# A change to a kernel

A Trainium2 kernel in Tile. Each change is traced through the code before it is run; then its result is given, and at the end why.

## The inputs

From the reference program:

~~~python
D_MODEL = 2048
BATCH = 1
SEQ = 512
DEPTH = 1
CTX_LEN = 256
GRID_W = 64
HEAD_DIM = 128
DA_HEADS = 8
DA_HALF = HEAD_DIM // 2
MLA_HEADS = 8
MLA_NOPE = 128
MLA_ROPE = 64
MLA_V = 128
Q_RANK = 384
KV_RANK = 256
ROPE_DIM = 64
ROPE_BASE = 10000.0
D_FF = 5632
CONV_W = 3
N_MOD = 6
EPS = 1e-6
Q_BLOCK = 128
DA_WIDTH = DA_HEADS * HEAD_DIM
MLA_WIDTH = MLA_HEADS * MLA_V
MIX_WIDTH = DA_WIDTH + MLA_WIDTH
MLA_QK = MLA_NOPE + MLA_ROPE
IN_WIDTH = 3 * DA_WIDTH + Q_RANK + KV_RANK + MLA_ROPE
DA_SCALE = 1.0 / math.sqrt(DA_HALF)
MLA_SCALE = 1.0 / math.sqrt(MLA_QK)
kernel_name = "hybrid_diffattn_mla_convffn_dit_layer"
_drawn_inputs = setup_inputs
def setup_inputs(seed: int = 0) -> dict:
    key = jax.random.key(seed)
    ks = jax.random.split(key, 24)
    f32 = jnp.float32
    def nrm(k, shape, fan_in, gain=1.0):
        return (gain * fan_in ** -0.5) * jax.random.normal(k, shape, f32)
    def gain(k, shape):
        return 1.0 + 0.05 * jax.random.normal(k, shape, f32)
    L = DEPTH
    return {
        "x": jax.random.normal(ks[0], (BATCH, SEQ, D_MODEL), f32),
        "c": jax.random.normal(ks[1], (BATCH, D_MODEL), f32),
        "ctx": jax.random.normal(ks[2], (BATCH, CTX_LEN, D_MODEL), f32),
        "c_ctx": jax.random.normal(ks[3], (D_MODEL,), f32),
        "w_ada": nrm(ks[4], (L, D_MODEL, N_MOD * D_MODEL), D_MODEL, 0.5),
        "b_ada": 0.02 * jax.random.normal(ks[5], (L, N_MOD * D_MODEL), f32),
        "norm1_w": gain(ks[6], (L, D_MODEL)),
        "w_in": nrm(ks[7], (L, D_MODEL, IN_WIDTH), D_MODEL),
        "q_norm_w": gain(ks[8], (L, Q_RANK)),
        "kv_norm_w": gain(ks[9], (L, KV_RANK)),
        "w_uq": nrm(ks[10], (L, Q_RANK, MLA_HEADS * MLA_QK), Q_RANK),
        "w_ukv": nrm(ks[11], (L, KV_RANK, MLA_HEADS * (MLA_NOPE + MLA_V)), KV_RANK),
        "lambda_q1": 0.1 * jax.random.normal(ks[12], (L, DA_HALF), f32),
        "lambda_k1": 0.1 * jax.random.normal(ks[13], (L, DA_HALF), f32),
        "lambda_q2": 0.1 * jax.random.normal(ks[14], (L, DA_HALF), f32),
        "lambda_k2": 0.1 * jax.random.normal(ks[15], (L, DA_HALF), f32),
        "subln_w": gain(ks[16], (L, HEAD_DIM)),
        "w_o": nrm(ks[17], (L, MIX_WIDTH, D_MODEL), MIX_WIDTH),
        "norm2_w": gain(ks[18], (L, D_MODEL)),
        "w_up": nrm(ks[19], (L, D_MODEL, 2 * D_FF), D_MODEL),
        "conv_w": nrm(ks[20], (L, CONV_W, D_FF), CONV_W),
        "conv_b": 0.02 * jax.random.normal(ks[21], (L, D_FF), f32),
        "w_down": nrm(ks[22], (L, D_FF, D_MODEL), D_FF),
        "final_w": gain(ks[23], (D_MODEL,)),
    }
def setup_inputs(seed=0):
    import zlib
    import numpy as np
    out = dict(_drawn_inputs(seed))
    spreads = {}
    factors = {'norm1_w': 8.0,
     'q_norm_w': 8.0,
     'kv_norm_w': 8.0,
     'w_uq': 3.329,
     'lambda_q1': 7.862,
     'lambda_k1': 3.184,
     'lambda_q2': 64.0,
     'lambda_k2': 7.039,
     'subln_w': 6.104,
     'norm2_w': 3.615,
     'conv_b': 8.0}
    for name, (base, spread) in spreads.items():
        noise = np.random.default_rng([zlib.crc32(name.encode()), seed]).standard_normal(out[name].shape)
        drawn = base * np.exp(spread * noise) if base else spread * noise
        out[name] = __import__('jax').numpy.asarray(drawn.astype(out[name].dtype))
    for name, factor in factors.items():
        out[name] = (out[name] * factor).astype(out[name].dtype)
    return out
~~~

## The kernel

This version passes the check below. Parts that the changes do not touch are left out, as marked.

~~~python
import math
from contextlib import ExitStack
import concourse.bass as bass
import concourse.tile as tile
from concourse import mybir
from concourse.masks import make_identity
from concourse._compat import with_exitstack
F32 = mybir.dt.float32
F32R = mybir.dt.float32r
BF16 = mybir.dt.bfloat16
AF = mybir.ActivationFunctionType
ALU = mybir.AluOpType
AX = mybir.AxisListType
PSUM = bass.MemoryType.PSUM
P = 128
D = 2048
KT = D // P
T = 512
C = 256
TT = T + C
GRID_W = 64
NH = 8
# ... lines 23 to 27 left out
DA_SCALE = 1.0 / math.sqrt(64)
MLA_SCALE = 1.0 / math.sqrt(192)
NKEY = TT // P
NQT = T // P
# ... lines 32 to 44 left out
def layer_kernel(ctx: ExitStack, tc: tile.TileContext, small, rope, c_row, cc_row, x_t, ctx_t, ada, ada_k,
                 w_g0, w_f, w_v, w_uqn, w_uqr, w_ukv, w_o, w_up0, w_up, w_dn, out_t):
    nc = tc.nc
    pe, ve, sc, gp = nc.tensor, nc.vector, nc.scalar, nc.gpsimd
    cst = ctx.enter_context(tc.tile_pool(name="cst", bufs=1))
    dram = ctx.enter_context(tc.tile_pool(name="dram", bufs=1, space=bass.MemoryType.DRAM))
    ps_s = tc.alloc_tile_pool(name="ps_s", bufs=2, space=PSUM)
    ps_b = tc.alloc_tile_pool(name="ps_b", bufs=4, space=PSUM)
    n = [0]
    def nm(s):
        n[0] += 1
        return f"{s}{n[0]}"
    def s_tile():
        return ps_s.tile([P, 1024], F32, tag="s", name=nm("s"))
    nb = [4]
    def b_tile(tag="b", bufs=None):
        return ps_b.tile([P, 512], F32, tag=tag, name=nm(tag), bufs=bufs or nb[0])
    def split(dst_h, dst_l, src, scale=None):
        if scale is None:
            sc.copy(dst_h, src)
            ve.tensor_tensor(dst_l, src, dst_h.bitcast(F32), op=ALU.subtract)
        else:
            sc.mul(dst_h, src, scale)
            ve.scalar_tensor_tensor(out=dst_l, in0=src, scalar=scale, in1=dst_h.bitcast(F32),
                                    op0=ALU.mult, op1=ALU.subtract)
    def wblock(src, cols=1024, pool=None):
        pool, full = (pool, cols) if pool else (wp, 1024)
        raw = pool.tile([P, full], F32, tag="wr", name=nm("wr"), bufs=3 if full == 1024 else 2)
        nc.sync.dma_start(raw[:, :cols], src)
        hi = pool.tile([P, full], F32R, tag="wh", name=nm("wh"), bufs=3)
        lo = pool.tile([P, full], F32R, tag="wl", name=nm("wl"), bufs=3)
        split(hi[:, :cols], lo[:, :cols], raw[:, :cols])
        return hi, lo
    def split_tiles(pool, tags, shape, bufs, src, scale=None):
        hl = [pool.tile(shape, F32R, tag=g, name=nm(g), bufs=bufs) for g in tags]
        split(hl[0], hl[1], src, scale)
        return hl
    def mm3(out, st, mv, start, stop, skip=False):
        kw = {"skip_group_check": True} if skip else {}
        pe.matmul(out, st[0], mv[0], start=start, stop=False, **kw)
        pe.matmul(out, st[0], mv[1], start=False, stop=False, **kw)
        pe.matmul(out, st[1], mv[0], start=False, stop=stop, **kw)
    sm = ctx.enter_context(tc.tile_pool(name="sm", bufs=1))
    sm.tile([P, 88], F32, name="edge")
    rim = ctx.enter_context(tc.tile_pool(name="rim", bufs=1, side="right"))
    rim.tile([P, 120], F32, name="rim")
    rp = tc.alloc_tile_pool(name="rp", bufs=1, side="right")
    ropet = rp.tile([P, 2, T], F32, name="ropet")
    smt = cst.tile([P, NSMALL], F32, name="smt")
    nc.sync.dma_start(smt, small)
    def col(name, j=0):
        o = OFF[name] + j
# ... lines 97 to 103 stand in the diff
    modx = cst.tile([P, 96], F32, name="modx")
    modc = cst.tile([P, 16], F32, name="modc")
    a1 = cst.tile([P, 2 * KT], F32, name="a1")
    b1 = cst.tile([P, KT], F32, name="b1")
    a2 = cst.tile([P, KT], F32, name="a2")
    neglam = cst.tile([P, 1], F32, name="neglam")
    subs = cst.tile([P, 1], F32, name="subs")
    silu_c = dram.tile([1, D], F32, name="silu_c")
    q0_d = dram.tile([2, P, T], F32, name="q0_d")
    cq_d = [dram.tile([2, P, T], F32, name=f"cq_d{i}") for i in range(3)]
    ckv_d = [dram.tile([2, P, TT], F32, name=f"ckv_d{i}") for i in range(2)]
    x1_d = [dram.tile([P, T], F32, name=f"x1_d{i}") for i in range(KT)]
    o_d = [dram.tile([P, T], F32, name=f"o_d{h}") for h in range(NH)]
    kr_d = dram.tile([2, P, TT], F32, name="kr_d")
    k_d = [dram.tile([2, P, TT], F32, name=f"k_d{h}") for h in range(NH)]
    v_d = [dram.tile([4, P, 2, NKEY, P], F32, name=f"v_d{i}") for i in range(2)]
    def apply_rope(out, ps, tmp):
        t2 = tmp()
        ve.tensor_tensor(out, ps, ropet[:, 0, :], op=ALU.mult)
        ve.stream_shuffle(t2, ps, mask=[i ^ 16 for i in range(32)])
        ve.tensor_tensor(t2, t2, ropet[:, 1, :], op=ALU.mult)
        ve.tensor_tensor(out, out, t2, op=ALU.add)
    def exp_ln_tables():
        tc.keep_in_program_order(sc.preload_act_table_set("natural_log_exp_and_others"))
    def rstd(out, ssq, dim, t1, t2):
        sc.activation(out, ssq, AF.Ln, bias=epst, scale=1.0 / dim)
        sc.activation(out, out, AF.Exp, scale=-0.5)
        ve.tensor_scalar(out=t1, in0=ssq, scalar1=1.0 / dim, scalar2=EPS, op0=ALU.mult, op1=ALU.add)
        ve.scalar_tensor_tensor(out=t2, in0=out, scalar=-0.5, in1=out, op0=ALU.mult, op1=ALU.mult)
        ve.tensor_tensor(t2, t2, t1, op=ALU.mult)
        ve.scalar_tensor_tensor(out=out, in0=t2, scalar=1.5, in1=out, op0=ALU.add, op1=ALU.mult)
    def gemv(pool, j, srcs, bufs=2):
        w = pool.tile([P, D], F32, tag="ada", name=nm("ada"), bufs=bufs)
        nc.sync.dma_start(w, ada[j])
        for i, (vec, dst) in enumerate(srcs):
# ... lines 139 to 141 left out
    ap_ = tc.alloc_tile_pool(name="ap", bufs=32, side="right")
    def a2k(dt=F32):
        return ap_.tile([P, 512], dt, tag="a2k", name=nm("a2k"))
# ... lines 145 to 147 left out
    st = tc.alloc_tile_pool(name="st", bufs=1, reuse_waits="tile")
# ... lines 149 to 156 left out
    ve.tensor_scalar(out=b1, in0=smt[:, OFF["b_ada"] + 16:OFF["b_ada"] + 32], scalar1=1.0, scalar2=None, op0=ALU.add)
# ... lines 158 to 166 left out
    def scales(u, ws=None):
        ws = ws or columns(u)
# ... lines 169 to 174 left out
        ws = []
# ... lines 176 to 181 left out
        ws = []
        for hf in range(2):
# ... lines 184 to 189 left out
        for hf, w in enumerate(ws):
# ... lines 191 to 194 left out
        ws = rows(kt)
        dst = [m[:, kt:kt + 1] for m in (modx, modc)]
# ... lines 197 to 200 left out
        wt = st.tile([P, KT, P], F32, tag="wt", name=nm("wt"), bufs=1)
# ... lines 202 to 209 left out
    with tc.manual_schedule(engines={mybir.EngineType.PE, mybir.EngineType.Activation, mybir.EngineType.DVE,
                                     mybir.EngineType.SP}):
# ... lines 212 to 214 left out
        for kt in range(KT):
# ... lines 216 to 233 left out
        for kt in range(KT):
# ... lines 235 to 248 left out
        for c0, c1 in ((0, T), (T, TT)):
# ... lines 250 to 272 left out
        ve.tensor_tensor_reduce(out=lt, in0=smt[:, o:o + 64], in1=smt[:, o + 64:o + 128], op0=ALU.mult,
                                op1=ALU.add, scale=1.0, scalar=0.0, accum_out=ls[:, i:i + 1])
    tc.keep_in_program_order(sc.activation(ls, ls, AF.Exp))
    ve.tensor_tensor(neglam, ls[:, 1:2], ls[:, 0:1], op=ALU.subtract)
    ve.tensor_scalar(out=neglam, in0=neglam, scalar1=-LAMBDA_INIT, scalar2=None, op0=ALU.add)
    ve.tensor_scalar(out=subs, in0=col("sub"), scalar1=1.0 - LAMBDA_INIT, scalar2=None, op0=ALU.mult)
    hx, hc = [], []
# ... lines 280 to 282 left out
    for kt in range(KT):
# ... lines 284 to 300 left out
        wh, wl = g0w[kt]
# ... lines 302 to 307 left out
    wp = ctx.enter_context(tc.tile_pool(name="wp", bufs=3, reuse_waits="tile"))
# ... lines 309 to 311 left out
    wready = []
# ... lines 313 to 322 left out
    kv = tc.alloc_tile_pool(name="kv", bufs=1, reuse_waits="tile")
    kvs = tc.alloc_tile_pool(name="kvs", bufs=2, reuse_waits="tile")
# ... lines 325 to 327 left out
    def next_gemv(pool, count):
        for _ in range(count):
            j = next(gv, None)
            if j is not None:
                gemv(pool, j, [(cb, modx)])
    lo, hi = slice(0, 64), slice(64, 128)
    def rtmp():
        return kv.tile([P, T], F32, tag="rt", name=nm("rt"), bufs=2)
# ... lines 336 to 338 left out
        kh, kl = (kvs.tile([P, TT], F32R, tag=g, name=nm(g)) for g in ("kh", "kl"))
# ... lines 340 to 345 left out
    def stacked_queries(pool, q, scale, bufs=2):
        qs = [pool.tile([P, T], F32R, tag=f"qs{i}", name=nm("qs"), bufs=bufs) for i in range(2)]
        for i, (r, o) in enumerate(((lo, hi), (hi, lo))):
            sc.mul(qs[i][r], q[r], scale)
            ve.scalar_tensor_tensor(out=qs[i][o], in0=q[r], scalar=scale, in1=qs[i][r].bitcast(F32),
                                    op0=ALU.mult, op1=ALU.subtract)
        return qs
# ... lines 353 to 361 left out
        t2 = kv.tile([P, TT], F32, tag="nq", name=nm("n2"), bufs=1)
# ... lines 363 to 365 left out
            hl = [kvs.tile([P, TT], F32R, tag=g, name=nm(g))[:, :width] for g in ("kh", "kl")]
            split(hl[0], hl[1], t)
            put(dst[i], hl)
    ckv = []
# ... lines 370 to 379 left out
    def feature(lat, ctxo):
        for hf in range(2):
            wh, wl = next_block()
            for j in range(8):
                kt = hf * 8 + j
                w = (wh[:, j * P:(j + 1) * P], wl[:, j * P:(j + 1) * P])
                mm3(lat, w, hx[kt], kt == 0, kt == KT - 1)
                if ctxo is not None:
                    mm3(ctxo, w, hc[kt], kt == 0, kt == KT - 1)
        ahead(2)
    latent_norm(ckv, TT, KVR, "kvn", ckv_d)
    for f in range(7):
        lat, co = b_tile(), s_tile()
# ... lines 393 to 395 left out
    cq = []
    for i in range(3):
        lat = b_tile()
# ... lines 399 to 403 left out
    latent_norm(cq, T, QR, "qn", cq_d)
    for half in range(2):
        s0, s1, b0, b1_ = s_tile(), s_tile(), b_tile(), b_tile()
        vo = [s0[:, :512], s0[:, 512:], s1[:, :512], s1[:, 512:], b0, b1_]
        for kb in range(8):
            wh, wl = next_block()
            for j in range(2):
                kt = kb * 2 + j
                w = (wh[:, j * 512:(j + 1) * 512], wl[:, j * 512:(j + 1) * 512])
                for t in range(NKEY):
                    src, o = (hx[kt], t * P) if t < 4 else (hc[kt], (t - 4) * P)
                    mm3(vo[t], (src[0][:, o:o + P], src[1][:, o:o + P]), w, kt == 0, kt == KT - 1)
            next_gemv(kv, 1 if (half * 8 + kb) % 3 else 2)
        ahead(2)
        for t in range(NKEY):
            for i, g in enumerate(split_tiles(kvs, ("kh", "kl"), [P, 4, P], 2, vo[t].rearrange("p (h d) -> p h d", h=4))):
                (nc.sync, gp)[half].dma_start(v_d[half][:, :, i, t].rearrange("h p d -> p h d"), g.bitcast(F32))
    kvs.release()
    kv.release()
# ... lines 423 to 592 stand in the diff
        else:
            q = pool.tile([P, T], F32, tag="sq", name=nm("sq"), bufs=2)[:, :x.shape[1]]
            sc.square(q, x)
            gp.tensor_tensor(out=ss, in0=ss, in1=q, op=ALU.add)
    for dt in range(KT):
        ve.scalar_tensor_tensor(out=a2[:, dt:dt + 1], in0=modx[:, 64 + dt:65 + dt], scalar=1.0,
                                in1=col("n2", dt), op0=ALU.add, op1=ALU.mult)
    db = sm.tile([P, 8], F32, name="db")
    ve.tensor_tensor(db, modx[:, 56:64], modx[:, 48:56], op=ALU.add)
    HT = T // 2
    h0, h1 = slice(0, HT), slice(HT, T)
    halves = (h0, h1)
    x1, ss = [], wo.tile([P, T], F32, name="ss")
    gv = iter([80 + i for i in range(16)])
    def residual(dt):
        xr = wo.tile([P, T], F32, tag="xr", name=nm("xr"), bufs=4)
# ... lines 609 to 630 stand in the diff
        for i in range(4):
            dt = g * 4 + i
            gated(dt, outs[i], residual(dt))
            gp.dma_start(x1_d[dt], x1[dt])
            add_square(wo, ss, x1[dt], dt == 0)
    KBS = [kb for j in range(4) for kb in (j, j + 4)]
    jobs = [("o", kb) for kb in range(8)] + [("n", kb) for kb in KBS] + [("u", b) for b in range(4)]
    for ft in range(3, NFT):
        for k in range(7):
            jobs.append(("p", ft, k))
            c, n_ = ft // FC, (ft % FC) * 7 + k
            if c and n_ in DOWN_AFTER:
                jobs.append(("d", c - 1, DOWN_AFTER.index(n_)))
    jobs += [("f", th, dp) for th in range(2) for dp in range(8)]
    last = len(jobs)
    sources = {"o": lambda kb: w_o[3, kb], "n": lambda kb: w_up0[kb], "u": lambda b: w_up[0, b % 2, b // 2],
               "d": lambda c, dp: w_dn[c, dp], "f": lambda th, dp: w_dn[NFC - 1, dp]}
    items_a, items_b = [], []
# ... lines 649 to 658 left out
    class Ring:
# ... lines 660 to 663 left out
        def pump(self):
            while self.n < len(self.items):
                if self.n >= self.bufs and self.left[self.items[self.n - self.bufs][0]]:
                    return
                key, src, uses = self.items[self.n]
# ... lines 669 to 677 left out
    hf, hx, t1, t2, t3, t4 = ([None] * KT for _ in range(6))
    spare, acts, live, sums_, ready = [], {}, {}, {}, {}
# ... lines 680 to 682 left out
        n_ = FEATURES.index(kt)
# ... lines 684 to 687 left out
        hx[kt] = (a2k(F32R), a2k(F32R, apb) if kt >= 8 else
                  mem["hp"].tile([P, T], F32R, tag="h12", name=nm("h12"), bufs=8))
    def normed(kt, c=slice(0, T)):
        ve.scalar_tensor_tensor(out=hf[kt][:, c], in0=x1[kt][:, c], scalar=a2[:, kt:kt + 1], in1=mem["r"][:, c],
                                op0=ALU.mult, op1=ALU.mult)
    def high(t, src, b=None):
# ... lines 694 to 697 left out
    def lower(t, src, b=None):
        hh, hl = t[:, h0].bitcast(F32), t[:, h1]
# ... lines 700 to 703 left out
    def parts(kt, f, cs=(0, 1)):
# ... lines 705 to 710 left out
        def first():
            t1[j] = a2k(F32R, apb)
            for t in (t3, t2, t4):
                t[j] = spare.pop(0) if spare else b2k(F32R)
            ve.tensor_tensor(d1, c[:, h1], a[:, h1], op=ALU.add)
        def second():
            ve.tensor_tensor(d3, a[:, h0], a[:, h1], op=ALU.subtract)
            high(t1[j], d1, b1_)
# ... lines 719 to 731 left out
        for _ in range(count):
            if queue:
                queue.pop(0)()
    def classical(out, kt, w, start, stop, cs=(0, 1)):
# ... lines 736 to 739 left out
        sc.activation(t, g, AF.Identity, scale=col("cw", NFT + ft), bias=col("cb", ft))
        return t
    def convolve(ft, g, t):
        ve.scalar_tensor_tensor(out=t[:, 1:], in0=g[:, :T - 1], scalar=col("cw", ft), in1=t[:, 1:],
                                op0=ALU.mult, op1=ALU.add)
        ve.scalar_tensor_tensor(out=t[:, :T - 1], in0=g[:, 1:], scalar=col("cw", 2 * NFT + ft), in1=t[:, :T - 1],
                                op0=ALU.mult, op1=ALU.add)
# ... lines 747 to 751 left out
        ve.tensor_tensor(t, t, u, op=ALU.mult)
        hl = [mem["ff"].tile([P, T], F32R, tag=g_, name=nm(g_), bufs=5) for g_ in ("ah", "al")]
# ... lines 754 to 756 left out
        ve.tensor_tensor(hl[1], t, hl[0].bitcast(F32), op=ALU.subtract)
# ... lines 758 to 763 left out
        ve.tensor_tensor(b, a, b, op=ALU.add)
# ... lines 765 to 794 left out
        key = ({1: "w21", 4: "w12", 5: "w22"}[k], ft)
# ... lines 796 to 806 left out
                hi, lo = ([wp.tile([P, 1024], F32R, tag=g, name=nm(g), bufs=3)] for g in ("wh", "wl"))
# ... lines 808 to 822 left out
    def last_projection(i):
        kb, w = jobs[i][1], [h[0] for h in ready[i][:2]]
# ... lines 825 to 831 left out
        outs, xr = live["o"], live["xr"]
# ... lines 833 to 836 left out
        def square(src, c=slice(0, T)):
            if c.start == 0:
                live["q"] = wo.tile([P, T], F32, tag="sq", name=nm("sq"), bufs=2)
            sc.square(live["q"][:, c], src[:, c])
            return live["q"]
# ... lines 842 to 853 left out
        po = s[:, :T]
        both(2)
        q1 = put(1)
        pe.matmul(po, ones32, ss, start=True, stop=False, skip_group_check=True)
        pe.matmul(po, ones32, live["q0"], start=False, stop=False, skip_group_check=True)
        both(3, (6,))
        pe.matmul(po, ones32, q1, start=False, stop=False, skip_group_check=True)
        both(3, (7,))
        q2 = put(2)
        pe.matmul(po, ones32, q2, start=False, stop=False, skip_group_check=True)
# ... lines 864 to 869 left out
        mem["ff"] = tc.alloc_tile_pool(name="ff", bufs=1, reuse_waits="tile")
        hp = mem["hp"] = tc.alloc_tile_pool(name="hp", bufs=1, side="right", reuse_waits="tile")
# ... lines 872 to 891 left out
        kb, n_ = jobs[i][1], KBS.index(jobs[i][1])
# ... lines 893 to 899 left out
        new = [KBS[n_ + 1] * 2 + j for j in range(2)] if n_ < 7 else []
        for kt in new:
# ... lines 902 to 906 left out
        for kt in new:
# ... lines 908 to 912 left out
    def third_tile(i):
# ... lines 914 to 919 left out
        if b == 1:
            mem["hp"].release()
            mem["mm"] = tc.alloc_tile_pool(name="mm", bufs=1, side="right", reuse_waits="tile")
# ... lines 923 to 1017 left out
        th, dp = jobs[i][1:]
        c, n_ = halves[th], i - (last - 16)
        outs = live.setdefault("f", {})
# ... lines 1021 to 1104 left out
    with tc.manual_schedule(engines={mybir.EngineType.PE, mybir.EngineType.Activation, mybir.EngineType.DVE,
# ... lines 1106 to 1112 left out
        for i, job in enumerate(jobs):
            if job == ("n", 0):
# ... lines 1115 to 1117 left out
                ps_b = tc.alloc_tile_pool(name="ps_m", bufs=3, space=PSUM, reuse_waits="tile")
# ... lines 1119 to 1196 left out
~~~

## The check

Each version is built for the chip and then run in the instruction-level simulator with its race detector on. The run must end, and the outputs must be finite and agree with the reference within bounds. A version can fail by a data race, a semaphore race, a deadlock, NaN or inf, wrong values, a read of memory that it has not written, or a refusal by the build. The simulator fills memory that was never written with NaN and refuses most reads of bytes that still belong to an earlier tile. Tile gives a tile its slot at its first write; tiles of one tag take their slots in the order in which the code first writes them, while other ready work may be reordered; a deadlock over slots is found when the kernel is built. The race detector takes semaphore waits and drains, with what follows from them, as order. Queue order serves between TensorE's matmuls and transposes, except in the row-tile case below; on another engine it does not order a compute instruction's write after an earlier compute instruction's read, whatever the distance. It also counts as data races, when nothing orders them, two engines on one PSUM bank and 32-partition quadrant, reads included; two matmuls from different row tiles of one tiling mode into one bank and quadrant; and two Pool instructions in which different Q7 cores both read or both write the same 16 partitions, the cores being counted from each operand's start partition. A wait on an engine's compute instruction covers its earlier compute instructions. Most reads of SBUF or PSUM bytes last written under another tensor's name are refused, padding included.

## Change 1, to the kernel above

~~~diff
--- before.py
+++ after.py
@@ -97,7 +97,8 @@
         return smt[:, o:o + 1]
     ident = cst.tile([P, P], F32, name="ident")
     make_identity(nc, ident)
-    ones32 = cst.tile([P, P], F32, name="ones32")
+    onesr = cst.tile([P, P], F32R, name="ones32")
+    ones32 = onesr.bitcast(F32)
     ve.memset(ones32, 1.0)
     epst = cst.tile([P, 1], F32, name="epst")
     ve.memset(epst, EPS)
@@ -423,170 +424,425 @@
     hcp.release()
     ps_b.release()
     ps_b = tc.alloc_tile_pool(name="ps_a", bufs=1, space=PSUM, reuse_waits="tile")
-    def scores_softmax(mms, pool, tag, bufs, l):
-        s = s_tile()
+    plan = []
+    def at(t, f, *a):
+        plan.append((t, len(plan), f, a))
+    live = {}
+    def fetch(key, src, cols=1024):
+        raw = wp.tile([P, 1024], F32, tag="wr", name=nm("wr"), bufs=3)
+        nc.sync.dma_start(raw[:, :cols], src)
+        live[key] = [raw[:, :cols]]
+    def high_part(key):
+        raw = live[key][0]
+        hi = wp.tile([P, 1024], F32R, tag="wh", name=nm("wh"), bufs=3)[:, :raw.shape[1]]
+        sc.copy(hi, raw)
+        live[key].append(hi)
+    def low_part(key):
+        raw, hi = live[key]
+        lo = wp.tile([P, 1024], F32R, tag="wl", name=nm("wl"), bufs=3)[:, :raw.shape[1]]
+        ve.tensor_tensor(lo, raw, hi.bitcast(F32), op=ALU.subtract)
+        live[key] = hi, lo
+    def block(t, key, src, cols=1024):
+        at(t - 12, fetch, key, src, cols)
+        at(t - 3.4, high_part, key)
+        at(t - 2.2, low_part, key)
+    def split_at(t, pools, tags, shape, bufs, src, keep, scale=None, width=0.6):
+        def first():
+            hl = [p.tile(shape, F32R, tag=g, name=nm(g), bufs=bufs) for p, g in zip(pools, tags)]
+            keep(hl)
+            first.hl = hl
+            if scale is None:
+                sc.copy(hl[0], src())
+            else:
+                sc.mul(hl[0], src(), scale)
+        def second():
+            hl = first.hl
+            if scale is None:
+                ve.tensor_tensor(hl[1], src(), hl[0].bitcast(F32), op=ALU.subtract)
+            else:
+                ve.scalar_tensor_tensor(out=hl[1], in0=src(), scalar=scale, in1=hl[0].bitcast(F32), op0=ALU.mult,
+                                        op1=ALU.subtract)
+        at(t, first)
+        at(t + width, second)
+    def score(key, mms):
+        s = live[key] = s_tile()
+        mms = mms()
         for c0, c1 in ((0, T), (T, TT)):
             for i, (a, b) in enumerate(mms):
                 pe.matmul(s[:, c0:c1], a, b[:, c0:c1], start=i == 0, stop=i == len(mms) - 1)
-        m = sm.tile([P, 1], F32, tag="m", name=nm("m"), bufs=4)
-        ve.tensor_reduce(out=m, in_=s[:, :TT], axis=AX.X, op=ALU.max, negate=True)
-        p = pool.tile([P, TT], F32, tag=tag, name=nm(tag), bufs=bufs)
-        sc.activation(p, s[:, :TT], AF.Exp, bias=m, accum_out=l)
-        return p
-    def weighted_values(pool, ws, v, dst, last=False):
-        po = b_tile("po", 1)
+    def peak(key):
+        m = live[key, "m"] = sm.tile([P, 1], F32, tag="m", name=nm("m"), bufs=4)
+        ve.tensor_reduce(out=m, in_=live[key][:, :TT], axis=AX.X, op=ALU.max, negate=True)
+    def exponent(key, tag, bufs, l):
+        p = live[key, "p"] = dp.tile([P, TT], F32, tag=tag, name=nm(tag), bufs=bufs)
+        sc.activation(p, live[key][:, :TT], AF.Exp, bias=live[key, "m"], accum_out=l())
+    def softmax(t, key, mms, tag, bufs, l, tall):
+        at(t, score, key, mms)
+        at(t + tall + 0.1, peak, key)
+        at(t + tall + 1.2, exponent, key, tag, bufs, l)
+        return t + tall + 2.4
+    def turn(h, kt):
+        pt = live["pt", h] = b_tile("pt", 1)
+        for qt in range(NQT):
+            pe.transpose(pt[:, qt * P:(qt + 1) * P], live["w", h, qt][:, kt * P:(kt + 1) * P], ident)
+    def values(h, kt):
+        if kt == 0:
+            live["po", h] = b_tile("po", 1)
+        mm3(live["po", h], live["v", h](kt), live["wt", h, kt], kt == 0, kt == NKEY - 1)
+    def weighted_values(t, h, step, dst, done=None):
         for kt in range(NKEY):
-            pt = b_tile("f", 2) if last and kt % 3 else b_tile("pt", 1)
-            for qt in range(NQT):
-                pe.transpose(pt[:, qt * P:(qt + 1) * P], ws[qt][:, kt * P:(kt + 1) * P], ident)
-            wth, wtl = split_tiles(pool, ("wth", "wtl"), [P, T], 2, pt)
-            mm3(po, v(kt), (wth, wtl), kt == 0, kt == NKEY - 1)
-        sc.copy(dst, po)
+            t0 = t + step * kt
+            at(t0, turn, h, kt)
+            split_at(t0 + 0.55, (dp, dp), ("wth", "wtl"), [P, T], 2, lambda: live["pt", h],
+                     lambda hl, kt=kt: live.__setitem__(("wt", h, kt), hl), width=0.7)
+            at(t0 + step - 0.2, values, h, kt)
+        def out():
+            o = dst()
+            sc.copy(o, live["po", h])
+            if done:
+                done(o)
+        at(t + step * NKEY + 0.6, out)
+    dp = tc.alloc_tile_pool(name="dp", bufs=1, reuse_waits="tile")
     da = tc.alloc_tile_pool(name="da", bufs=1, reuse_waits="tile")
+    vals = lambda g: dp.tile([P, TT], F32R, tag=g, name=nm(g), bufs=2)
+    head_tile = lambda g: dp.tile([P, TT], F32, tag=g, name=nm(g), bufs=2)
+    SPANS = [17, 23.2, 23.2, 23.2, 23.2, 23.2, 23.2, 19] + [21, 22.8, 21, 22.8, 21, 22.8, 21, 16]
+    BASE = [sum(SPANS[:i]) for i in range(17)]
     klz = [da.tile([P, 2, TT], F32R, name=nm("klz")) for _ in range(2)]
     for t in klz:
         for i, r in enumerate((hi, lo)):
             gp.memset(t[r, i].bitcast(F32), 0.0)
-    def da_rtmp():
-        return da.tile([P, T], F32, tag="rt", name=nm("rt"), bufs=2)
-    def da_queries(h):
-        if h == 0:
-            qs = [da.tile([P, T], F32R, tag=f"qs{i}", name=nm("qs"), bufs=2) for i in range(2)]
-            for i in range(2):
-                nc.sync.dma_start(qs[i].bitcast(F32), q0_d[i])
-            return qs
-        lat = b_tile("f", 2)
-        feature(lat, None)
-        q = da_rtmp()
-        apply_rope(q, lat, da_rtmp)
-        return stacked_queries(da, q, DA_SCALE)
-    def da_head(h, qs):
+    def first_queries():
+        qs = live["q", 0] = [da.tile([P, T], F32R, tag=f"qs{i}", name=nm("qs"), bufs=2) for i in range(2)]
+        for i in range(2):
+            nc.sync.dma_start(qs[i].bitcast(F32), q0_d[i])
+    def load_keys(h):
         ks = da.tile([P, 2, TT], F32R, tag="ks", name=nm("ks"), bufs=2)
         kl = klz[h % 2]
         for i, r in enumerate((lo, hi)):
             nc.sync.dma_start(ks[r].bitcast(F32), k_d[h][0].rearrange("(i p) n -> p i n", i=2))
             nc.sync.dma_start(kl[r, i].bitcast(F32), k_d[h][1][r])
-        v = da.tile([P, 2, NKEY, P], F32R, tag="v", name=nm("v"), bufs=2)
-        nc.sync.dma_start(v.bitcast(F32), v_d[h // 4][h % 4])
-        ws = []
+        live["k", h] = ks, kl
+    def load_values(h):
+        hl = [vals(g) for g in ("vh", "vl")]
+        for i in range(2):
+            nc.sync.dma_start(hl[i].bitcast(F32), v_d[h // 4][h % 4][:, i].rearrange("p k d -> p (k d)"))
+        live["v", h] = lambda kt: [g[:, kt * P:(kt + 1) * P] for g in hl]
+    def da_feature(h, kt):
+        if kt == 0:
+            live["f", h] = b_tile("f", 2)
+        wh, wl = live["wf", h, kt // 8]
+        o = kt % 8 * P
+        mm3(live["f", h], (wh[:, o:o + P], wl[:, o:o + P]), hx[kt], kt == 0, kt == KT - 1)
+    def turned(t, src, tmp, keep):
+        def first():
+            first.q, first.t = tmp(), tmp()
+            ve.tensor_tensor(first.q, src(), ropet[:, 0, :], op=ALU.mult)
+            ve.stream_shuffle(first.t, src(), mask=[i ^ 16 for i in range(32)])
+        def second():
+            ve.tensor_tensor(first.t, first.t, ropet[:, 1, :], op=ALU.mult)
+            ve.tensor_tensor(first.q, first.q, first.t, op=ALU.add)
+            keep(first.q)
+        at(t, first)
+        at(t + 1.5, second)
+    def stacked_at(t, key, q, tile_, scale):
+        def top(i, r):
+            live.setdefault(key, []).append(tile_(i))
+            sc.mul(live[key][i][r], live[q][r], scale)
+        def bottom(i, r, o):
+            qs = live[key][i]
+            ve.scalar_tensor_tensor(out=qs[o], in0=live[q][r], scalar=scale, in1=qs[r].bitcast(F32), op0=ALU.mult,
+                                    op1=ALU.subtract)
+        for i, (r, o) in enumerate(((lo, hi), (hi, lo))):
+            at(t + 0.7 * i, top, i, r)
+            at(t + 0.7 * i + 0.8, bottom, i, r, o)
+    def da_tile(tag):
+        return da.tile([P, T], F32, tag=tag, name=nm(tag), bufs=2)
+    def da_norm(h, qt):
+        rl = live["rl", h, qt] = sm.tile([P, 2], F32, tag="rl", name=nm("rl"), bufs=4)
+        ve.reciprocal(rl, live["l", h, qt])
+    def da_second(h, qt):
+        p = live[("s", h, qt, 1), "p"]
+        gp.tensor_scalar(out=p, in0=p, scalar1=live["rl", h, qt][:, 1:2], scalar2=neglam, op0=ALU.mult, op1=ALU.mult)
+    def da_first(h, qt):
+        p = live[("s", h, qt, 0), "p"]
+        sc.mul(p, p, live["rl", h, qt][:, 0:1])
+    def da_sum(h, qt):
+        p, p1 = (live[("s", h, qt, i), "p"] for i in range(2))
+        gp.tensor_tensor(out=p, in0=p, in1=p1, op=ALU.add)
+        live["w", h, qt] = p
+    def da_mms(h, qt, i):
+        (ks, kl), q, c = live["k", h], live["q", h][i], slice(qt * P, qt * P + P)
+        return [(q[:, c], ks[:, i]), (q[:, c], kl[:, i])]
+    def da_sums(h, qt, i):
+        if i == 0:
+            live["l", h, qt] = sm.tile([P, 2], F32, tag="l", name=nm("l"), bufs=4)
+        return live["l", h, qt][:, i:i + 1]
+    FIRST = -9.0
+    at(FIRST, first_queries)
+    at(FIRST, load_keys, 0)
+    for hf in range(2):
+        live["wf", 1, hf] = wready.pop(0)
+    for h in range(NH):
+        b, step = BASE[h], SPANS[h] / 8
         for qt in range(NQT):
-            c = slice(qt * P, (qt + 1) * P)
-            l = sm.tile([P, 2], F32, tag="l", name=nm("l"), bufs=4)
-            ps = [scores_softmax([(qs[i][:, c], ks[:, i]), (qs[i][:, c], kl[:, i])], da, f"p{i}", (8, 3)[i],
-                                 l[:, i:i + 1]) for i in range(2)]
-            rl = sm.tile([P, 2], F32, tag="rl", name=nm("rl"), bufs=4)
-            ve.reciprocal(rl, l)
-            gp.tensor_scalar(out=ps[1], in0=ps[1], scalar1=rl[:, 1:2], scalar2=neglam, op0=ALU.mult, op1=ALU.mult)
-            ve.scalar_tensor_tensor(out=ps[0], in0=ps[0], scalar=rl[:, 0:1], in1=ps[1], op0=ALU.mult, op1=ALU.add)
-            ws.append(ps[0])
-        o = da.tile([P, T], F32, tag="o", name=nm("o"), bufs=2)
-        weighted_values(da, ws, lambda kt: (v[:, 0, kt], v[:, 1, kt]), o)
-        nc.sync.dma_start(o_d[h], o)
+            for i in range(2):
+                t = softmax(b + (2 * qt + i) * step, ("s", h, qt, i), lambda h=h, qt=qt, i=i: da_mms(h, qt, i),
+                            f"p{i}", (8, 3)[i], lambda h=h, qt=qt, i=i: da_sums(h, qt, i), 0.7)
+            at(t, da_norm, h, qt)
+            at(t + 0.2, da_second, h, qt)
+            at(t + 0.2, da_first, h, qt)
+            at(t + 1.5, da_sum, h, qt)
+        at(b + 2, load_values, h)
+        if h + 1 < NH:
+            at(b + 1, load_keys, h + 1)
+            f0, pace = (FIRST, 0.75) if h == 0 else (b - 6, (SPANS[h] - 0.3) / 16)
+            if h:
+                for hf in range(2):
+                    block(f0 + 8 * hf * pace, ("wf", h + 1, hf), w_f[7 + h, hf])
+            for kt in range(KT):
+                at(f0 + pace * kt, da_feature, h + 1, kt)
+            t = f0 + pace * KT
+            turned(t, lambda h=h: live["f", h + 1], lambda: da_tile("rt"),
+                   lambda q, h=h: live.__setitem__(("qr", h + 1), q))
+            stacked_at(t + 3, ("q", h + 1), ("qr", h + 1), lambda i: da.tile([P, T], F32R, tag=f"qs{i}", name=nm("qs"),
+                                                                             bufs=2), DA_SCALE)
+        weighted_values(BASE[h + 1] + 4.8, h, 3.05 if h < 7 else 2.7, lambda: dp.tile([P, T], F32, tag="o", name=nm("o"), bufs=2),
+                        lambda o, h=h: nc.sync.dma_start(o_d[h], o))
+    pools = {}
+    def open_latents():
+        ap_.release()
+        mc = pools["mc"] = tc.alloc_tile_pool(name="mc", bufs=1, side="right", reuse_waits="tile")
+        ma = pools["ma"] = tc.alloc_tile_pool(name="ma", bufs=1, side="right", reuse_waits="tile")
+        def latents(src, width):
+            hl = [mc.tile([P, width], F32R, name=nm("cn")) for _ in range(2)]
+            for i in range(2):
+                nc.sync.dma_start(hl[i].bitcast(F32), src[i])
+            return hl
+        live["cq"] = [latents(d, T) for d in cq_d]
+        live["ckv"] = [latents(d, TT) for d in ckv_d]
+        krh, krlz = live["kr"] = ma.tile([P, TT], F32R, name="krh"), ma.tile([P, 2, TT], F32R, name="krlz")
+        nc.sync.dma_start(krh.bitcast(F32), kr_d[0])
+        for i, (r, z) in enumerate(((lo, hi), (hi, lo))):
+            gp.memset(krlz[z, i].bitcast(F32), 0.0)
+            nc.sync.dma_start(krlz[r, i].bitcast(F32), kr_d[1][r])
+    def ma_tile(tag, width=T, bufs=2, dt=F32R):
+        return pools["ma"].tile([P, width], dt, tag=tag, name=nm(tag), bufs=bufs)
+    def latent_split(t, src, tags, keep, width, scale=None, c=None):
+        def first():
+            hl = keep(lambda: [ma_tile(g, TT if c else T) for g in tags])
+            first.hl = [g[:, c] for g in hl] if c else hl
+            if scale is None:
+                sc.copy(first.hl[0], src())
+            else:
+                sc.mul(first.hl[0], src(), scale)
+        def second():
+            h_, l_ = first.hl
+            if scale is None:
+                ve.tensor_tensor(l_, src(), h_.bitcast(F32), op=ALU.subtract)
+            else:
+                ve.scalar_tensor_tensor(out=l_, in0=src(), scalar=scale, in1=h_.bitcast(F32), op0=ALU.mult,
+                                        op1=ALU.subtract)
+        at(t, first)
+        at(t + width, second)
+    def query_tile(key, w, o, first):
+        po = live[key] = b_tile("f", 2)
+        for j in range(3):
+            mm3(po, [g[:, o + j * P:o + j * P + P] for g in live[w]], live["cq"][j], j == 0, j == 2)
+    def key_tile(key, w, o, c0, c1):
+        po = live[key] = b_tile("f", 2)[:, :c1 - c0]
+        for j in range(2):
+            mm3(po, [g[:, o + j * P:o + j * P + P] for g in live[w]], [g[:, c0:c1] for g in live["ckv"][j]], j == 0,
+                j == 1)
+    def value_tile(p, t):
+        po = live["vf", p, t] = b_tile("f", 2)[:, :256]
+        for j in range(2):
+            o = 512 + j * 256
+            mm3(po, [g[:, t * P:(t + 1) * P] for g in live["ckv"][j]], [g[:, o:o + 256] for g in live["kw", p]], j == 0,
+                j == 1)
+    def rotary_queries(t, p):
+        at(t, query_tile, ("rf", p), ("rw", p), 0, True)
+        turned(t + 2.2, lambda: live["rf", p], lambda: ma_tile("rt", bufs=3, dt=F32),
+               lambda q: live.__setitem__(("qr", "m", p), q))
+        stacked_at(t + 5.2, ("qs", p), ("qr", "m", p), lambda i: ma_tile(f"ms{i}"), MLA_SCALE)
+    def head_queries(t, h):
+        p, i = h // 2, h % 2
+        at(t, query_tile, ("nf", h), ("qw", p), i * 384, True)
+        latent_split(t + 2.2, lambda: live["nf", h], ("qnh", "qnl"),
+                     lambda new: live.setdefault(("qn", h), new()), 0.7, MLA_SCALE)
+    def head_keys(t, h):
+        p, i = h // 2, h % 2
+        def keep(new):
+            if ("kn", h) not in live:
+                live["kn", h] = new()
+            return live["kn", h]
+        for t_, c0, c1, w in ((t, 0, T, 0.7), (t + 2.4, T, TT, 0.45)):
+            at(t_, key_tile, ("kf", h, c0), ("kw", p), i * 256, c0, c1)
+            latent_split(t_ + (1.5 if c0 == 0 else 0.85), lambda c0=c0: live["kf", h, c0], ("knh", "knl"), keep, w,
+                         None, slice(c0, c1))
+    def head_values(t, p, kts):
+        def first(kt):
+            if kt % 3 == 0:
+                live["mv", p, kt // 3] = [vals(g) for g in ("vh", "vl")]
+            live["mvs", p, kt] = [g[:, kt % 3 * 256:kt % 3 * 256 + 256] for g in live["mv", p, kt // 3]]
+            sc.copy(live["mvs", p, kt][0], live["vf", p, kt])
+        def second(kt):
+            h_, l_ = live["mvs", p, kt]
+            ve.tensor_tensor(l_, live["vf", p, kt], h_.bitcast(F32), op=ALU.subtract)
+        for n_, kt in enumerate(kts):
+            t_ = t + 2.5 * n_
+            at(t_, value_tile, p, kt)
+            at(t_ + 0.85, first, kt)
+            at(t_ + 1.3, second, kt)
+    def mla_mms(h, qt):
+        c, i = slice(qt * P, qt * P + P), h % 2
+        (qh, ql), (kh, kl), qs, (krh, krlz) = live["qn", h], live["kn", h], live["qs", h // 2], live["kr"]
+        return [(qh[:, c], kh), (qh[:, c], kl), (ql[:, c], kh), (qs[i][:, c], krh), (qs[i][:, c], krlz[:, i])]
+    def mla_sums(h, qt):
+        l = live["ml", h, qt] = sm.tile([P, 1], F32, tag="ml", name=nm("ml"), bufs=4)
+        return l
+    def mla_norm(h, qt):
+        l, p = live["ml", h, qt], live[("ms", h, qt), "p"]
+        ve.reciprocal(l, l)
+        ve.tensor_scalar(out=p, in0=p, scalar1=l, scalar2=None, op0=ALU.mult)
+        live["w", 8 + h, qt] = p
+    oraw = [None] * 16
+    def open_outputs():
+        da.release()
+        pools["mq"] = tc.alloc_tile_pool(name="mq", bufs=1, reuse_waits="tile")
+    def raw_tile(i):
+        oraw[i] = pools["mq"].tile([P, T], F32, tag="or", name=nm("or"), bufs=16)
+        return oraw[i]
+    def sub_norm(t, h):
+        def tile_(g, dt=F32):
+            t_ = live["sub", g] = pools["mq"].tile([P, T], dt, tag=g, name=nm(g), bufs=1)
+            return t_
+        def load():
+            nc.sync.dma_start(raw_tile(h), o_d[h])
+        def square():
+            sc.square(tile_("sq"), oraw[h])
+        def high_():
+            live["sub", "hi"] = tile_("sr", F32R)
+            sc.copy(live["sub", "hi"], live["sub", "sq"])
+        def low_():
+            live["sub", "lo"] = tile_("s2", F32R)
+            gp.tensor_tensor(out=live["sub", "lo"], in0=live["sub", "sq"], in1=live["sub", "hi"].bitcast(F32),
+                             op=ALU.subtract)
+        def total():
+            po = live["sub", "po"] = b_tile("f", 2)
+            for i, g in enumerate(("hi", "lo")):
+                pe.matmul(po, onesr, live["sub", g], start=i == 0, stop=i == 1)
+        def root():
+            po, s1, rs = live["sub", "po"], tile_("sq"), tile_("sr")
+            sc.activation(rs, po, AF.Ln, bias=epst, scale=1.0 / P)
+            sc.activation(s1, po, AF.Identity, bias=epst, scale=1.0 / P)
+        def power():
+            rs, s1, t2 = live["sub", "sr"], live["sub", "sq"], tile_("s2")
+            sc.activation(rs, rs, AF.Exp, scale=-0.5)
+            sc.mul(oraw[h], oraw[h], subs)
+            gp.tensor_tensor(out=t2, in0=rs, in1=rs, op=ALU.mult)
+            gp.tensor_tensor(out=t2, in0=t2, in1=s1, op=ALU.mult)
+            gp.tensor_scalar(out=t2, in0=t2, scalar1=-0.5, scalar2=1.5, op0=ALU.mult, op1=ALU.add)
+            gp.tensor_tensor(out=rs, in0=rs, in1=t2, op=ALU.mult)
+            gp.tensor_tensor(out=oraw[h], in0=oraw[h], in1=rs, op=ALU.mult)
+        at(t, load)
+        at(t + 3.5, square)
+        at(t + 4.3, high_)
+        at(t + 5, low_)
+        at(t + 8, total)
+        at(t + 8.8, root)
+        at(t + 10.3, power)
+    at(BASE[7] - 4.5, open_latents)
+    at(BASE[8] + 6.5, open_outputs)
+    for p in range(NH // 2):
+        b = BASE[7 + 2 * p]
+        f = 7 if p else 3.5
+        block(b + f, ("rw", p), w_uqr[p], 384)
+        block(b + f + 3, ("qw", p), w_uqn[p], 768)
+        block(b + f + 6, ("kw", p), w_ukv[p])
+        rotary_queries(b + f, p)
+        head_queries(b + f + 3, 2 * p)
+        head_keys(b + f + 6, 2 * p)
+        b = BASE[8 + 2 * p]
+        head_queries(b + 1, 2 * p + 1)
+        head_keys(b + 4, 2 * p + 1)
+        head_values(b + 11.2, p, range(3))
+        head_values(BASE[9 + 2 * p] + 0.6, p, range(3, 6))
     for h in range(NH):
-        da_head(h, da_queries(h))
-    ap_.release()
-    mc = tc.alloc_tile_pool(name="mc", bufs=1, side="right", reuse_waits="tile")
-    def latents(src, width):
-        hl = [mc.tile([P, width], F32R, name=nm("cn")) for _ in range(2)]
-        for i in range(2):
-            nc.sync.dma_start(hl[i].bitcast(F32), src[i])
-        return hl
-    cqn = [latents(d, T) for d in cq_d]
-    ckvn = [latents(d, TT) for d in ckv_d]
-    ma = tc.alloc_tile_pool(name="ma", bufs=1, side="right", reuse_waits="tile")
-    def latent_pair(pr):
-        pool = mb if pr % 2 else ma
-        wh, wl = wblock(w_uqr[pr], 384)
-        po = b_tile("f", 2)
-        for j in range(3):
-            mm3(po, (wh[:, j * P:(j + 1) * P], wl[:, j * P:(j + 1) * P]), cqn[j], j == 0, j == 2)
-        qr = ma.tile([P, T], F32, tag="qr", name=nm("qr"), bufs=1)
-        apply_rope(qr, po, lambda: ma.tile([P, T], F32, tag="rt", name=nm("rt"), bufs=2))
-        qs = stacked_queries(pool, qr, MLA_SCALE, 1)
-        qn, kn, vs = [], [], []
-        qw = wblock(w_uqn[pr], 768)
-        kw = wblock(w_ukv[pr])
-        def queries_keys(i):
-            po = b_tile("f", 2)
-            for j in range(3):
-                o = i * 384 + j * P
-                mm3(po, [w[:, o:o + P] for w in qw], cqn[j], j == 0, j == 2)
-            qn.append(split_tiles(ma, ("qnh", "qnl"), [P, T], 2, po, MLA_SCALE))
-            t = [ma.tile([P, TT], F32R, tag=g, name=nm(g), bufs=2) for g in ("knh", "knl")]
-            for c0, c1 in ((0, T), (T, TT)):
-                po = b_tile("f", 2)[:, :c1 - c0]
-                for j in range(2):
-                    o = i * 256 + j * P
-                    mm3(po, [w[:, o:o + P] for w in kw], [c[:, c0:c1] for c in ckvn[j]], j == 0, j == 1)
-                split(t[0][:, c0:c1], t[1][:, c0:c1], po)
-            kn.append(t)
-        queries_keys(0)
-        for t in range(NKEY):
-            po = b_tile("f", 2)[:, :256]
-            for j in range(2):
-                o = 512 + j * 256
-                mm3(po, [c[:, t * P:(t + 1) * P] for c in ckvn[j]], [w[:, o:o + 256] for w in kw], j == 0, j == 1)
-            vs.append(split_tiles(pool, ("mvh", "mvl"), [P, 256], 6, po))
-        queries_keys(1)
-        return qs, qn, kn, vs
-    mb = None
-    nxt = latent_pair(0)
-    da.release()
+        b, step = BASE[8 + h], SPANS[8 + h] / 4
+        for qt in range(NQT):
+            t = softmax(b + qt * step, ("ms", h, qt), lambda h=h, qt=qt: mla_mms(h, qt), "p0", 8,
+                        lambda h=h, qt=qt: mla_sums(h, qt), 1.75)
+            at(t, mla_norm, h, qt)
+        at(b, live.__setitem__, ("v", 8 + h),
+           lambda kt, h=h: [g[:, h % 2 * P:h % 2 * P + P] for g in live["mvs", h // 2, kt]])
+        last_ = h == NH - 1
+        weighted_values(BASE[9 + h] + (2.0 if last_ else 1.0), 8 + h, 2.8 if last_ else 2.5 if h == 6 else 3.3,
+                        lambda h=h: raw_tile(8 + h))
+        sub_norm(b + 7, h)
+    wtiles = iter([(g, kb) for g in range(3) for kb in range(8)])
+    osp = []
+    def wo_fetch():
+        nxt = next(wtiles, None)
+        if nxt:
+            fetch(("wo",) + nxt, w_o[nxt])
+    def open_projection():
+        for g in ("ma", "mc"):
+            pools[g].release()
+        rp.release()
+        for g in ("apa", "apb"):
+            pools[g] = tc.alloc_tile_pool(name=g, bufs=16, side="right", reuse_waits="tile")
+        live["wo"] = [s[:, o:o + 512] for s in (s_tile(), s_tile()) for o in (0, 512)]
+    def a2k(dt=F32, pool=None):
+        return (pool or pools["apa"]).tile([P, 512], dt, tag="a2k", name=nm("a2k"))
+    def whole_split(t, h):
+        def first():
+            osp.append((a2k(F32R), a2k(F32R, pools["apb"])))
+            sc.copy(osp[h][0], oraw[h])
+        def second():
+            ve.tensor_tensor(osp[h][1], oraw[h], osp[h][0].bitcast(F32), op=ALU.subtract)
+        at(t, first)
+        at(t + 0.7, second)
+    def project(outs, i, kt, w):
+        o = (kt % 2) * 512 + i * P
+        mm3(outs[i], (w[0][:, o:o + P], w[1][:, o:o + P]), osp[kt], kt == 0, kt == 15)
+    def project_at(kb, j, i):
+        project(live["wo"], i, kb * 2 + j, live["wo", 0, kb])
+    tw = BASE[15] + 14.8
+    at(tw - 2.4, open_projection)
+    for kb in range(8):
+        t = tw + 8 * 0.9 * kb
+        at(t - 14, wo_fetch)
+        at(t - 3.4, high_part, ("wo", 0, kb))
+        at(t - 2.2, low_part, ("wo", 0, kb))
+        for j in range(2):
+            whole_split(max(t + (1.0 if kb == 7 else 3.6) * j - 3, tw - 2.2 + j), 2 * kb + j)
+            for i in range(4):
+                order = (i * 2 + j) if kb == 7 else (j * 4 + i)
+                at(t + 0.9 * order, project_at, kb, j, i)
+    t = tw + 8 * 0.9 * 8
+    for n_ in range(2):
+        at(t - 14 + 7.2 * n_, wo_fetch)
+    at(t - 3.4, high_part, ("wo", 1, 0))
+    at(t - 2.2, low_part, ("wo", 1, 0))
+    def run_plan():
+        for _, _, f, a in sorted(plan, key=lambda x: x[:2]):
+            f(*a)
+    with tc.manual_schedule(engines={mybir.EngineType.PE, mybir.EngineType.Activation, mybir.EngineType.DVE,
+                                     mybir.EngineType.SP, mybir.EngineType.Pool}):
+        run_plan()
+    pools["mq"].release()
+    dp.release()
+    apa, apb = pools["apa"], pools["apb"]
+    ps_b.release()
+    ps_b = tc.alloc_tile_pool(name="ps_c", bufs=4, space=PSUM, reuse_waits="tile")
     bp = tc.alloc_tile_pool(name="bp", bufs=16, reuse_waits="tile")
     def b2k(dt=F32):
         return bp.tile([P, 512], dt, tag="b2k", name=nm("b2k"))
-    oraw = [None] * 16
-    mb = tc.alloc_tile_pool(name="mb", bufs=1, side="right", reuse_waits="tile")
-    krh, krlz = mb.tile([P, TT], F32R, name="krh"), mb.tile([P, 2, TT], F32R, name="krlz")
-    nc.sync.dma_start(krh.bitcast(F32), kr_d[0])
-    for i, (r, z) in enumerate(((lo, hi), (hi, lo))):
-        gp.memset(krlz[z, i].bitcast(F32), 0.0)
-        nc.sync.dma_start(krlz[r, i].bitcast(F32), kr_d[1][r])
-    def sub_norm(h):
-        q, rs, t2 = (mb.tile([P, T], F32, tag=g, name=nm(g), bufs=1) for g in ("sq", "sr", "s2"))
-        oraw[h] = b2k()
-        nc.sync.dma_start(oraw[h], o_d[h])
-        sc.square(q, oraw[h])
-        po = b_tile("f", 2)
-        pe.matmul(po, ones32, q, start=True, stop=True)
-        rstd(rs, po, P, mb.tile([P, T], F32, tag="sq", name=nm("s1"), bufs=1), t2)
-        ve.scalar_tensor_tensor(out=oraw[h], in0=oraw[h], scalar=subs, in1=rs, op0=ALU.mult, op1=ALU.mult)
-    for h in range(NH):
-        i = h % 2
-        if i == 0:
-            qs, qn, kn, vs = nxt
-        ws = []
-        for qt in range(NQT):
-            c = slice(qt * P, (qt + 1) * P)
-            l = sm.tile([P, 1], F32, tag="ml", name=nm("ml"), bufs=4)
-            p = scores_softmax([(qn[i][0][:, c], kn[i][0]), (qn[i][0][:, c], kn[i][1]), (qn[i][1][:, c], kn[i][0]),
-                                (qs[i][:, c], krh), (qs[i][:, c], krlz[:, i])], mb, "w", 8, l)
-            ve.reciprocal(l, l)
-            ve.tensor_scalar(out=p, in0=p, scalar1=l, scalar2=None, op0=ALU.mult)
-            ws.append(p)
-        if i == 0 and h + 2 < NH:
-            nxt = latent_pair(h // 2 + 1)
-        sub_norm(h)
-        oraw[8 + h] = b2k()
-        weighted_values(mb, ws, lambda kt: [v[:, i * P:(i + 1) * P] for v in vs[kt]], oraw[8 + h], h == NH - 1)
-    mb.release()
-    ma.release()
-    mc.release()
-    rp.release()
-    ps_b.release()
-    ps_b = tc.alloc_tile_pool(name="ps_c", bufs=4, space=PSUM, reuse_waits="tile")
     tp = tc.alloc_tile_pool(name="tp", bufs=8, reuse_waits="tile")
-    apa, apb = (tc.alloc_tile_pool(name=n_, bufs=16, side="right", reuse_waits="tile") for n_ in ("apa", "apb"))
-    def a2k(dt=F32, pool=apa):
-        return pool.tile([P, 512], dt, tag="a2k", name=nm("a2k"))
     wo = tc.alloc_tile_pool(name="wo", bufs=1, reuse_waits="tile")
     cb = wo.tile([P, D], F32, name="cb2")
     nc.sync.dma_start(cb, silu_c.to_broadcast([P, D]))
-    osp = []
-    for h in range(16):
-        hl = a2k(F32R), a2k(F32R, apb)
-        split(hl[0], hl[1], oraw[h])
-        osp.append(hl)
     def add_square(pool, ss, x, first):
         if first:
             sc.square(ss, x)
@@ -609,22 +865,26 @@
         nc.sync.dma_start(xr, x_t[dt])
         x1.append(b2k())
         return xr
-    def project(outs, i, kt, w):
-        o = (kt % 2) * 512 + i * P
-        mm3(outs[i], (w[0][:, o:o + P], w[1][:, o:o + P]), osp[kt], kt == 0, kt == 15)
     def gated(dt, po, xr, c=slice(0, T)):
         ve.scalar_tensor_tensor(out=x1[dt][:, c], in0=po[:, c], scalar=modx[:, 32 + dt:33 + dt], in1=xr[:, c],
                                 op0=ALU.mult, op1=ALU.add)
     for g in range(3):
         if g % 2:
             outs = [b_tile() for _ in range(4)]
-        else:
+        elif g:
             s0, s1 = s_tile(), s_tile()
             outs = [s0[:, :512], s0[:, 512:], s1[:, :512], s1[:, 512:]]
-        for kb in range(8):
-            if g:
-                next_gemv(wo, 1)
-            w = wblock(w_o[g, kb])
+        else:
+            outs = live["wo"]
+        for kb in range(8 if g else 0):
+            next_gemv(wo, 1)
+            if ("wo", g, kb) not in live:
+                w = wblock(w_o[g, kb])
+            else:
+                if len(live["wo", g, kb]) == 1:
+                    high_part(("wo", g, kb))
+                    low_part(("wo", g, kb))
+                w = live["wo", g, kb]
             order = [(j, i) for j in range(2) for i in range(4)]
             for j, i in sorted(order, key=lambda t: t[1]) if kb == 7 else order:
                 project(outs, i, kb * 2 + j, w)
~~~

### Trace

1. Hunks in order.
- Hunk 1: `ones32` becomes an F32 view of a new F32R tile `onesr`; the memset goes through the view.
- Hunk 2a: the attention phase becomes a timed `plan`, sorted and traced in one `tc.manual_schedule` over PE, ACT, DVE, SP and Pool. PSUM: `s` (2 x 2 banks), `f` (2), `pt` (1), `po` (1). `wp` tags `wr`, `wh`, `wl` (3 each).
- Hunk 2b: new pool `dp` (`p0` 8, `p1` 3, `vh`/`vl` 2, `wth`/`wtl` 2, `o` 2); `da` lives until BASE[8]+6.5; `mc`, `ma`, `mq`, `apa`, `apb` open inside the plan.
- Hunk 2c: `sub_norm` on ACT/Pool with an F32R ones-matmul; projection group 0 moves into the plan on both `s` tiles.
- Hunk 3: the `g` loop takes `live["wo"]` and prefetched blocks.

2. Times. BASE[1]=17, BASE[7]=156.2, BASE[8]=175.2, then 196.2, 219, 240, 262.8, 283.8, 306.6, BASE[15]=327.6, BASE[16]=343.6; `tw`=342.4. A slot is reusable without a cycle when the old tile's readers are traced before the new first write. PSUM holds 4+2+1+1 = 8 banks.

3. `s` slots. DA head 0: step 2.125; score at t, `peak` t+0.8, `exponent` t+1.9; the score two later comes at t+4.25. MLA: `exponent` at t+2.95, step at least 4. Last MLA exponent: 327.6+12+2.95 = 342.55. First `project_at` write into s0 is at 342.4; s0 takes the slot of qt=2 (read at 338.55). s1 is first written at order 2, 344.2, after 342.55. No cycle.

4. `pt` and `po`. `turn` at t0, copy t0+0.55, subtract t0+1.25, `values` t0+step-0.2 (at least +2.3), next `turn` at t0+step. The lambda `live["pt", h]` therefore resolves to the right kt. `po`: head 6 starts 161.0, `out` 179.9; head 7 starts 180.0, first `values` 182.5, `out` 196.8; MLA 0 starts 197.2, `out` 217.6; MLA 1 starts 220. MLA 6: 328.6, `out` 344.2; MLA 7 `turn` 345.6, first `values` 348.2. Each reader precedes the next writer.

5. Are weights ready at `turn`? DA head h: qt=3, i=1 scores at b+20.3, t = b+23.4, `da_sum` b+24.9; `turn` at b+28. Head 7: `da_sum` 177.4 against 180.0. MLA 0: `mla_norm` 175.2+15.75+4.15 = 195.1 against 197.2. MLA 7: 343.75 against 345.6.

6. `p0` (8 slots). The tile of head h+2, qt 0 reuses that of head h, qt 0. Head 0's last `turn`: 21.8+15.25 = 37.05; head 2's first exponent 42.1. Head 6's last turn 176.25; MLA 0's first exponent 178.15. Head 7's last turn 193.5; MLA 1's 199.15. `p1` (3): freed by `da_sum` at most 7.5 after its score, reused three qt later.

7. `vh`/`vl` (2 slots), shared by DA and MLA. Head 2 loads at 42.2; head 0's last `values` is 39.9. Head 7 loads 158.2; head 5's last is 155.9. mv(0,0) is written 187.25 over head 6 (last 179.1). mv(0,1) at 197.65 over head 7 (last 180+16.2-0.2 = 196.0). MLA 0 reads kt=2 at 206.9, kt=3 at 210.2, after the writes at 197.65 to 203.1. mv(1,0) at 231.05: MLA 1's kt=2 at 220+9.9-0.2 = 229.7. mv(1,1) at 241.45: kt=5 at 239.6. All 768 columns are written, 3 x 256.

8. `f` (2 slots). Feature h+1 runs b-6 to b+15.5, is read at b+16.9; next starts b+17.2. `q` of head 1 is complete at 3+3+1.5 = 7.5 (needed 17); for h≥1 at b+21.4 (needed b+23.2). The feature for head 7 is read at 149.9; `ap_.release()` at 151.7 follows the last `hx` read. Head 7 span: rf 159.7 (read 161.9), nf 162.7 (164.9/165.6), kf 165.7 (167.2/167.9), kf 168.1 (168.95/169.4). MLA even span, offsets: nf 1 (3.9), kf 4 (6.2), kf 6.4 (7.7), vf 11.2 (12.5), vf 13.7 (15.0), `total` 15 (`root` 15.8), vf 16.2. Odd span: vf 0.6, 3.1, 5.6 (6.9), rf 7 (9.2), nf 10 (12.9), kf 13 (15.2), `total` 15 (15.8), kf 15.4 over kf 13 (read 15.2). Tight, yet in order.

9. Weight slots. `wr`: a fetch three later should follow `low_part`. MLA p=0 fetches 147.7, 150.7, 153.7; the last DA block's low part is 136.25. `wh`: kw(0) is read until vf at 201.8; kw(1) high part at 196.2+13-3.4 = 205.8. rw(1) high at 199.8 over rw(0) (159.7); qw(1) at 202.8 over qw(0) (176.2). p=3: kw(3) read until 333.2; wo highs at 339, 346.2, 353.4. wo fetches at 328.4+7.2kb; low parts 340.2+7.2kb; the fetch three later is 350.0+7.2kb. `wready.pop(0)` twice relies on left-out lines; in the old code `feature` took two blocks after `ahead(2)`.

10. `ma` tags. `qn`/`kn` (2): head 2 written at 196.2+12.2 over head 0 (last score 190.95); head 3 at 222.2 over head 1 (last 213.3). `ms0`/`ms1` 2 slots: pair 2 replaces pair 0. `mla_mms` for head 0 at 175.2 finds `qs` (166.4), `qn`, `kn`. `krlz` halves are memset and loaded before use.

11. Releases. `da.release()` at 181.7: last `da` read is head 7's score at 172.8. `open_projection` at 340.0: last `ma` read is the score at 339.6; last `mc` read 333.2; last rope about 294.5. `mq` opens at 181.7; first `raw_tile` at 182.2, after `o_d[0]` was stored long before; `o_d[7]` at 196.8. Order: `mq`, then `dp`, released on the left; `ma`, `mc`, `rp` on the right.

12. `sub_norm`. `sq`: square +3.5, read +4.3 and +5; replaced at +8.8. `sr`/`s2` are read by `total` at +8, replaced at +8.8 and +10.3. `t2 = -0.5*rs²*s1+1.5` matches `rstd`. Pool operands are all SBUF, all from partition 0. `power` of head 7 is at 344.9; `whole_split` of head 7 at 342.4+21.6+0.6 = 364.6. `oraw[15]` is written at 363.0, split at 390.8. `osp.append` order rises with h: 340.2, 343.0, 346.6.

13. Operand legality of `onesr`. It feeds an F32R matmul while its only writer is `ve.memset` through an F32 view. The writer exists under the same tile name, and 1.0 is exact. Whether a rounding check objects: the Trainium skill does not say. `klz`, a matmul operand, is filled by the same kind of memset plus bitcast DMAs, which makes acceptance likely without proving it.

14. Values. DA: p0/l0 + neglam·p1/l1, same formula. `values` slices `(k d)` by kt·128. MLA value columns `h%2*P` equal the old `i*P`.

15. Hunk 3. `live` is rebound only in left-out later lines, past this loop. ("wo",1,0) holds (hi, lo), ("wo",1,1) holds the raw tile and is split in the loop; the rest use `wblock`. `b2k` and `gated` for g=0 read the `s` tiles.

16. Space. `dp` is 24+9+12+8+4 = 57 KiB; `da` 40; `wp` 36; `mc` 24; `ma` about 43: 200 KiB without `rp` 4 and small pools while `da` and `ma` overlap (151.7 to 181.7). With `mq` (38) for `da` it is 2 KiB less. Parts of the remaining constant pools, `NSMALL` among them, are left out, so the total cannot be formed against about 208 KiB.

17. Weighing. No slot cycle, early read or wrong index turned up. The riskiest access is kf at odd offset 15.4, closed by the subtract traced at 15.2. Open risks are SBUF space and the `onesr` check, both build refusals. A pass is the likeliest outcome.

Verdict before the run: it passes the check (chance of passing: 62 in 100).

### Result

The version passed the check. It also gave the right result on a Trainium2 chip.

## Why change 1 passed

A near version read memory that it had not written, or went out of bounds:

~~~text
RuntimeError: Attempt to read data for sbuf tensor a2k1638_8128 (id: 1349) accessed memory that's potentially conflicting with
  - rt1290_6670 (line 630, id: 1089)
~~~

From that version to this one:

~~~diff
--- before.py
+++ after.py
@@ -817,5 +817,5 @@
         at(t - 2.2, low_part, ("wo", 0, kb))
         for j in range(2):
-            whole_split(max(t + 3.6 * j - 3, tw - 2.2 + j), 2 * kb + j)
+            whole_split(max(t + (1.0 if kb == 7 else 3.6) * j - 3, tw - 2.2 + j), 2 * kb + j)
             for i in range(4):
                 order = (i * 2 + j) if kb == 7 else (j * 4 + i)
~~~

The place that the repair changes is the last block of projection group 0. The rule comes from the code: `run_plan` traces by time, so a tile's writer must be traced before its first reader.

For kb = 7, t = 342.4 + 50.4 = 392.8, and `order = (i * 2 + j)` pulls the first matmul of j = 1 to t + 0.9 = 393.7. Its `mm3` reads both halves of `osp[15]`. For kb < 7, `j * 4 + i` puts that read at t + 3.6, which protects the 3.6 offset there.

In the near version, `t + 3.6 * j - 3` placed the `sc.copy` at 393.4 and the subtract into `osp[15][1]` at 394.1, after the read at 393.7. The matmul read an unwritten tile. The message names an `a2k` tile over `rt1290`. These are likely `osp[15][1]` in `apb` and the `rt` tile of the released `ma` pool; the message gives no pool.

`(1.0 if kb == 7 else 3.6)` moves the copy to 390.8 and the subtract to 391.5, ahead of 393.7 and after `oraw[15]` is written at 363.0. A chip run of the near version: not run; it would likely multiply by stale bytes.

The trace in hindsight. The deciding check is missing: step 12 set the split at 390.8 against its input (363.0), not against its first reader at 393.7. Step 17 named kf as riskiest. Steps 3 to 11 carried the forecast; their times recount correctly.

Step 16 is false twice: "`da` 40" is 12+12+8+4 = 36 KiB, so `mq` (38) makes it 2 KiB more, not "2 KiB less". Step 15, "only in left-out later lines": the rebinding `spare, acts, live, sums_, ready = ...` is printed, after the loop. Step 15 also has `b2k` read the `s` tiles: it only makes the tile for `x1`, and `gated` alone reads them.

Step 9 rested on left-out lines for `wready`; step 13 guessed from `klz`. The build settles SBUF space and `onesr`.

To carry over. In a time-sorted plan where one loop trip changes its consumer order (`order` for kb == 7), compare the time of the last write of each split pair with the earliest matmul that reads it on that trip, not only with the split's input.
